# A change to a kernel

A Trainium2 kernel in Tile. Each change is traced through the code before it is run; then its result is given, and at the end why.

## The inputs

From the reference program:

~~~python
D_MODEL = 1024
BATCH = 1
SEQ = 512
DEPTH = 1
N_BRANCH = 4
MIX = D_MODEL // 4
ML_HEADS = 4
ML_DH = MIX // ML_HEADS
ML_CHUNK = 64
GLA_HEADS = 4
GLA_DH = MIX // GLA_HEADS
GLA_RANK = 16
GLA_TAU = 16.0
GLA_CHUNK = 16
CONF_WIDTH = 31
SC_WIDTH = 3
FFN_WIDTH = 3
FFN_HIDDEN = ((8 * D_MODEL // 3 + 255) // 256) * 256
EPS = 1e-6
IN_SPLITS = (
    ("ml_q", MIX), ("ml_k", MIX), ("ml_v", MIX), ("ml_o", MIX),
    ("ml_i", ML_HEADS), ("ml_f", ML_HEADS),
    ("gla_q", MIX), ("gla_k", MIX), ("gla_v", MIX), ("gla_r", MIX), ("gla_a", GLA_RANK),
    ("conf", 2 * MIX),
    ("sc", 3 * MIX),
    ("gate", N_BRANCH * D_MODEL),
)
IN_WIDTH = sum(w for _, w in IN_SPLITS)
POOL_WIDTH = D_MODEL // 2
POOL_GROUPS = 4
POOL_GROUP_DIM = POOL_WIDTH // POOL_GROUPS
POOL_WINDOWS = (2, 4, 8, 16)
N_HEADS = 8
HEAD_DIM = 64
ATTN_WIDTH = N_HEADS * HEAD_DIM
ROT_DIM = HEAD_DIM // 4
ROPE_THETA = 500000.0
IDX_HEADS = 8
IDX_DIM = 64
TOPK_MAX = 256
Q_BLOCK = 128
def setup_inputs(seed=0):
    out = dict(first_inputs(seed))
    for name, value in second_inputs(seed + 1).items():
        if name != "x":
            out[name + "_2"] = value
    return out
def setup_inputs(seed=0):
    import zlib
    import numpy as np
    out = dict(_drawn_inputs(seed))
    spreads = {}
    factors = {'tm_post_g': 3.066,
     'cm_post_g': 3.112,
     'ml_i_bias': 64.0,
     'ml_norm_g': 7.443,
     'gla_a_bias': 6.866,
     'gla_norm_g': 6.089,
     'conf_dw_b': 8.0,
     'conf_ln_g': 6.412,
     'conf_ln_b': 34.152,
     'conf_out_b': 25.09,
     'merge_gate_b': 8.0,
     'conv_b_2': 4.422,
     'norm_mix_g_2': 2.955,
     'norm_ffn_g_2': 3.384}
    for name, (base, spread) in spreads.items():
        noise = np.random.default_rng([zlib.crc32(name.encode()), seed]).standard_normal(out[name].shape)
        drawn = base * np.exp(spread * noise) if base else spread * noise
        out[name] = __import__('jax').numpy.asarray(drawn.astype(out[name].dtype))
    for name, factor in factors.items():
        out[name] = (out[name] * factor).astype(out[name].dtype)
    return out
~~~

## The kernel

This version passes the check below. Parts that the changes do not touch are left out, as marked.

~~~python
from contextlib import ExitStack
import numpy as np
import concourse.bass as bass
import concourse.tile as tile
from concourse import mybir
from concourse._compat import with_exitstack
F32 = mybir.dt.float32
F32R = mybir.dt.float32r
I32 = mybir.dt.int32
AF = mybir.ActivationFunctionType
ALU = mybir.AluOpType
AX = mybir.AxisListType
PSUM = bass.MemoryType.PSUM
S = 512
D = 1024
KT = D // 128
FF = 2816
KF = FF // 128
EPS = 1e-6
AHEAD = 400
HALVES = ((0, 256), (256, 512))
NEG = -1.0e30
FILL = -3.0e38
MARK = -3.4e38
VECS = [
    ("tm_pre_g", 8), ("tm_post_g", 8), ("cm_pre_g", 8), ("cm_post_g", 8), ("ada_b", 48), ("c", 8),
    ("if_bias", 1), ("ml_norm_g", 2), ("gla_a_bias", 2), ("gla_norm_g", 2),
    ("conf_dw_w", 62), ("conf_dw_b", 2), ("conf_ln_g", 2), ("conf_ln_b", 2), ("conf_out_b", 8),
    ("sc_dw_w", 6), ("merge_gate_b", 32), ("ffn_dw_w", 132),
    ("norm_mix_g_2", 8), ("pool_scale_2", 4), ("norm_ffn_g_2", 8), ("conv_w_2", 132), ("conv_b_2", 44),
]
VOFF = {}
_o = 0
for _n, _w in VECS:
    VOFF[_n] = _o
    _o += _w
VTOT = _o
VSTART = 88
MT1 = ["gq0", "gq1", "gk0", "gk1", "ifa", "ca0", "cg0", "ca1", "cg1", "gv0", "gv1",
       "mq0", "mq1", "mk0", "mk1", "mv0", "mv1", "gr0", "gr1", "mo0", "mo1",
       "sb0", "sc0", "sx0", "sb1", "sc1", "sx1"]
NST = 8
PP, P_Q, P_K, PV0, PV1, PG = 4, 3, 3, 8, 10, (0,0,0,0,0,12,12,12)
NF = 4
ADA_PE = (1,)
WSTEP = (1, 1, 1, 1, 1, 1, 1, 1)
XSTEP = (2, 2, 2, 2, 0, 0, 0, 0)
MT2 = ["ik", "iq0", "iq1", "iq2", "iq3", "p0", "p1", "p2", "p3", "v0", "v1", "v2", "v3",
       "q0", "q1", "q2", "q3", "k0", "k1", "k2", "k3"]
@with_exitstack
def block_kernel(ctx, tc, io, dbg=None):
    nc = tc.nc
    V, A, G, T = nc.vector, nc.scalar, nc.gpsimd, nc.tensor
    const = ctx.enter_context(tc.tile_pool(name="const", bufs=1))
    sm = ctx.enter_context(tc.tile_pool(name="sm", bufs=3))
    wr = ctx.enter_context(tc.tile_pool(name="wr", bufs=3))
    wh = ctx.enter_context(tc.tile_pool(name="wh", bufs=3))
    wl = ctx.enter_context(tc.tile_pool(name="wl", bufs=3))
    hp = ctx.enter_context(tc.tile_pool(name="hp", bufs=1))
    yp = ctx.enter_context(tc.tile_pool(name="yp", bufs=1))
    xp = ctx.enter_context(tc.tile_pool(name="xp", bufs=1))
    ps = ctx.enter_context(tc.tile_pool(name="ps", bufs=1, space=PSUM))
    PSB = {"acc": 3, "pa": 1, "pb": 1, "pc": 1, "tp": 2}
    def bank(tag):
        return ps.tile([128, 512], F32, tag=tag, name=tag, bufs=PSB[tag])
    vec = const.tile([128, VTOT], F32, name="vec")
    cst = const.tile([128, 129], F32, name="cst")
    ones = cst[:, 128:129]
    mod = const.tile([128, 48], F32, name="mod")
    gcols = const.tile([128, 4, 8], F32, name="gcols")
    G.memset(ones, 1.0)
    ident = cst[:, 0:128]
    def vcol(name, j):
        o = VOFF[name] + j
        return vec[:, o:o + 1]
    def vcols(name, n, j=0):
        o = VOFF[name] + j
        return vec[:, o:o + n]
    hmg, htap = vcols("merge_gate_b", 32), vcols("conf_dw_w", 62)
    hln_g, hln_b, hml_g, hgla_g = (vcols(n, 2) for n in ("conf_ln_g", "conf_ln_b", "ml_norm_g", "gla_norm_g"))
    def load_consts():
        nc.sync.dma_start(out=vec[:, VSTART:], in_=io["vec"][:, VSTART:])
        for t in (hmg, htap, hln_g, hln_b, hml_g, hgla_g):
            V.tensor_scalar(t, t, 0.5, None, op0=ALU.mult)
    def dump(name, ap):
        if dbg is not None and name in dbg:
            nc.sync.dma_start(out=dbg[name], in_=ap)
    floor = [0]
    def wraw(src, n=1024):
        raw = wr.tile([128, 1024], F32, tag="raw", name="raw")
        if src is not None:
            nc.sync.dma_start(out=raw[:, :n], in_=src)
        return raw[:, :n]
    def split(hi, lo, src):
        A.activation(hi, src, AF.Copy)
        V.tensor_sub(lo, src, hi.bitcast(F32))
    def wload(src, n=1024):
        with tc.high_priority(offset=max(1, min(AHEAD, tc.cur_priority - floor[0]))):
            raw = wraw(src, n)
            hi = wh.tile([128, 1024], F32R, tag="hi", name="hi")[:, :n]
            lo = wl.tile([128, 1024], F32R, tag="lo", name="lo")[:, :n]
            split(hi, lo, raw)
        return hi, lo
    def mm3(out, wh_, wl_, ah, al, start, stop):
        T.matmul(out, wh_, ah, start=start, stop=False)
        T.matmul(out, wh_, al, start=False, stop=False)
        T.matmul(out, wl_, ah, start=False, stop=stop)
    def gemm_w(acc, w, act, t0, t1, k0=0, k1=KT, last=KT):
        for k in range(k0, k1):
            sl = slice((k - k0) * 128, (k - k0 + 1) * 128)
            mm3(acc, w[0][:, sl], w[1][:, sl], act[0][:, k, t0:t1], act[1][:, k, t0:t1], k == 0, k == last - 1)
    def gemm(src, act):
        acc = bank("acc")
        gemm_w(acc, wload(src), act, 0, 512)
        return acc
    def gemm_t(srcs, act, out):
        kn = KT // len(srcs)
        n = 1024 // kn
        for i, src in enumerate(srcs):
            w = [t.rearrange("p (k n) -> p k n", n=n) for t in wload(src)]
            for b in range(4):
                t = slice(b * 128, (b + 1) * 128)
                for k in range(kn):
                    q = i * kn + k
                    ah, al = act[0][:, q, t], act[1][:, q, t]
                    for m, (a, x_) in enumerate(((ah, w[0]), (ah, w[1]), (al, w[0]))):
                        T.matmul(out[b], a, x_[:, k], start=(q == 0 and m == 0 and b * n % 512 == 0),
                                 stop=(q == KT - 1 and m == 2), skip_group_check=True)
    def hold(w, src):
        with tc.high_priority(offset=AHEAD):
            split(w[0], w[1], wraw(src))
        return w
    class Group:
        def __init__(self, srcs, slots, accs):
            n0 = len(srcs) - len(slots)
            self.accs = accs
            self.w = [wload(s) for s in srcs[:n0]]
            self.todo = list(zip(slots, srcs[n0:]))
            self.done = [[0, 0] for _ in srcs]
        def mm(self, m, k, half, act):
            t0, t1 = HALVES[half]
            sl = slice(k * 128, (k + 1) * 128)
            wh_, wl_ = self.w[m][0][:, sl], self.w[m][1][:, sl]
            a, ah, al = self.accs[m][:, t0:t1], act[0][:, k, t0:t1], act[1][:, k, t0:t1]
            for n, (w_, x_) in enumerate(((wh_, ah), (wh_, al), (wl_, ah))):
                T.matmul(a, w_, x_, start=(k == 0 and n == 0 and half == 0), stop=(k == KT - 1 and n == 2 and half == 1),
                         skip_group_check=True)
        def step(self, k, half, act, nlast=3):
            if self.todo:
                w, src = self.todo.pop(0)
                split(w[0], w[1], wraw(src))
                self.w.append(w)
            if half == 1 and KT - nlast <= k < KT - 1:
                return
            for m in range(len(self.w)):
                for q in range(self.done[m][half], k + 1):
                    self.mm(m, q, half, act)
                self.done[m][half] = k + 1
    def rsqrt(src, scale, n):
        s = sm.tile([128, 16], F32, tag="rs_s", name="rs_s")[:, :n]
        i = sm.tile([128, 16], I32, tag="rs_i", name="rs_i")[:, :n]
        y = sm.tile([128, 16], F32, tag="rs_y", name="rs_y")[:, :n]
        u = sm.tile([128, 16], F32, tag="rs_u", name="rs_u")[:, :n]
        V.tensor_scalar(s, src, scale, EPS, op0=ALU.mult, op1=ALU.add)
        V.tensor_scalar(i, s.bitcast(I32), 1, None, op0=ALU.logical_shift_right)
        V.tensor_scalar(y.bitcast(I32), i, -1, 0x5F3759DF, op0=ALU.mult, op1=ALU.add)
        if n <= 2:
            m = sm.tile([128, 2], F32, tag="rs_m", name="rs_m")[:, :n]
            V.tensor_scalar(m, src, -0.5 * scale, -0.5 * EPS, op0=ALU.mult, op1=ALU.add)
            for _ in range(3):
                for c in range(n):
                    yc, uc = y[:, c:c + 1], u[:, c:c + 1]
                    V.scalar_tensor_tensor(uc, yc, m[:, c:c + 1], yc, op0=ALU.mult, op1=ALU.mult)
                    V.scalar_tensor_tensor(yc, uc, 1.5, yc, op0=ALU.add, op1=ALU.mult)
            return y
        for _ in range(3):
            V.tensor_tensor(u, y, y, op=ALU.mult)
            V.scalar_tensor_tensor(u, u, -0.5, s, op0=ALU.mult, op1=ALU.mult)
            V.scalar_tensor_tensor(y, u, 1.5, y, op0=ALU.add, op1=ALU.mult)
        return y
    def colsum(out, parts, nb=4):
        for b in range(nb):
            for n, p in enumerate(parts):
                T.matmul(out[:, b:b + 1], p[:, b * 128:(b + 1) * 128], ones[:, 0:1], start=(n == 0),
                         stop=(n == len(parts) - 1))
    def rowcast(y, nb=4, rb=None):
        rb = bank("tp") if rb is None else rb
        for b in range(nb):
            T.transpose(rb[:, b * 128:(b + 1) * 128], y[:, b:b + 1].to_broadcast([128, 128]), ident)
        return rb
    def rowscale(parts, scale):
        pc = bank("tp")
        colsum(pc, parts)
        return rowcast(rsqrt(pc[:, 0:4], scale, 4))
    def accumulate(dst, x, tmp, first, **kw):
        A.activation(dst if first else tmp, x, AF.Square, **kw)
        if not first:
            V.tensor_tensor(dst, dst, tmp, op=ALU.add)
    def new_h():
        return (hp.tile([128, KT, 512], F32R, tag="hh", name="hh"),
                hp.tile([128, KT, 512], F32R, tag="hl", name="hl"))
    cb = const.tile([128, D], F32, name="cb")
    def ada(i):
        raw = wraw(io["ada"][i])
        V.scalar_tensor_tensor(raw, raw, 1.0, cb, op0=ALU.mult, op1=ALU.mult, accum_out=mod[:, i:i + 1])
        V.tensor_tensor(mod[:, i:i + 1], mod[:, i:i + 1], vcol("ada_b", i), op=ALU.add)
    def pre_gain(n, j, name):
        c = (8, 32)[n] + j
        V.scalar_tensor_tensor(gcols[:, 2 * n, j:j + 1], mod[:, c:c + 1], 1.0, vcol(name, j),
                               op0=ALU.add, op1=ALU.mult)
    def post_gain(n, j, name):
        c = (16, 40)[n] + j
        V.tensor_tensor(gcols[:, 2 * n + 1, j:j + 1], mod[:, c:c + 1], vcol(name, j), op=ALU.mult)
    class Post:
        def __init__(self, tmp, sums, x, y, gain):
            self.tmp, self.sums, self.x, self.y, self.gain = tmp, sums, x, y, gain
        def add(self, m, acc, t0=0, t1=512):
            n = t1 - t0
            s = [q[:, t0:t1] for q in self.sums]
            z, x, g = self.y[:, m, t0:t1], self.x[:, m, t0:t1], self.gain[:, m:m + 1]
            if m == 0:
                A.activation(s[0], acc, AF.Square)
# ... lines 223 to 236 left out
        def rows(self, t0, t1):
# ... lines 238 to 242 left out
            u = sm.tile([128, 4], F32, tag="pu", name="pu")[:, :nb]
# ... lines 244 to 254 left out
    s0 = const.tile([128, 4], F32, name="s0")
    half1 = ExitStack()
    sp4 = half1.enter_context(tc.tile_pool(name="sp4", bufs=4))
    def m4(name, dtype=F32):
        return sp4.tile([128, 1084], dtype, tag="m4", name=name)
    stage = ExitStack()
    qkp = stage.enter_context(tc.tile_pool(name="qkp", bufs=1))
    e3 = qkp.tile([128, 4, 2, 512], F32, tag="x3", name="e3")
    gq, gk = e3[:, 0], e3[:, 1]
    with tc.tile_pool(name="st", bufs=1) as st:
        def sraw(src):
            raw = st.tile([128, 1024], F32, tag="sraw", name="sraw", bufs=4)
            nc.sync.dma_start(out=raw, in_=src)
            return raw
        def ada_st(i):
            raw = sraw(io["ada"][i])
            V.scalar_tensor_tensor(raw, raw, 1.0, cb, op0=ALU.mult, op1=ALU.mult, accum_out=mod[:, i:i + 1])
        x0 = xp.tile([128, KT, 512], F32, tag="x", name="x0")
# ... lines 273 to 276 left out
        ccol = sm.tile([128, KT], F32, tag="ccol", name="ccol", bufs=1)
        A.activation(ccol, vcols("c", 8), AF.Silu)
        scb1 = sm.tile([128, KT], F32, tag="scb1", name="scb1", bufs=1)
        V.tensor_scalar(scb1, vcols("ada_b", 8, 8), 1.0, None, op0=ALU.add)
        wstf = [st.tile([128, NF, 1024], F32R, name=f"wst{n}") for n in range(2)]
        wst = [(wstf[0][:, m], wstf[1][:, m]) for m in range(NF)]
        wst += [(m4(f"whi{m}", F32R)[:, 0:1024], m4(f"wlo{m}", F32R)[:, 0:1024]) for m in range(NF, NST - 3)]
        accs = [bank(t) for t in ("acc", "acc", "acc", "pa", "pb", "pc", "tp")]
        done = [0] * NST
        ready = 0
        def steps(ms, act, j):
            for m in ms:
                for k in range(done[m], j + 1):
                    sl = slice(k * 128, (k + 1) * 128)
                    mm3(accs[m], wst[m][0][:, sl], wst[m][1][:, sl], act[0][:, k], act[1][:, k], k == 0, k == KT - 1)
                done[m] = j + 1
        ssx = st.tile([128, 512], F32, name="ssx")
        def xload(j):
            nc.sync.dma_start(out=x0[:, j], in_=io["xT"][:, j])
            sq = ssx if j == 0 else st.tile([128, 512], F32, tag="sq", name="sq", bufs=2)
            A.activation(sq, x0[:, j], AF.Square)
            if j:
                V.tensor_tensor(ssx, ssx, sq, op=ALU.add)
        nx = 0
        rx = None
        for j in range(KT):
# ... lines 303 to 318 left out
            if j not in (KT - 3, KT - 2):
                steps(range(min(ready, NF)), xg, j)
            if nx == KT and rx is None:
                pc = bank("tp")
                colsum(pc, [ssx])
# ... lines 324 to 326 left out
        for j in range(2):
            V.scalar_tensor_tensor(gq[:, j], accs[j], 0.125, rx, op0=ALU.mult, op1=ALU.mult)
        for j in range(2):
            V.tensor_tensor(gk[:, j], accs[2 + j], rx, op=ALU.mult)
        accs += [bank("acc") for _ in range(NST - 7)]
        load_consts()
        shp = bank("tp")
        for j in range(KT):
# ... lines 335 to 343 left out
            t = st.tile([128, 512], F32, tag="nt", name="nt", bufs=2)
# ... lines 345 to 349 left out
        shs = sm.tile([128, KT, 2], F32R, tag="sh", name="sh", bufs=1)
# ... lines 351 to 356 left out
        shr = st.tile([128, 512], F32, tag="nt", name="shr", bufs=2)[0:2]
# ... lines 358 to 361 left out
        shw = sm.tile([128, NF], F32, tag="shw", name="shw", bufs=1)
        V.tensor_reduce(shw, tp[:, 0:2 * NF].rearrange("p (m n) -> p m n", n=2), axis=AX.X, op=ALU.add)
        dump("h1", h[0].bitcast(F32))
    pend = dict(zip(MT1[NF:NST], accs[NF:]))
    floor[0] = tc.cur_priority
    with tc.tile_pool(name="p1", bufs=1) as p1:
        def t2(tag="tmp", bufs=3):
            return p1.tile([128, 512], F32, tag=tag, name=tag, bufs=bufs)
        def bo():
            return (p1.tile([128, 2, 512], F32R, tag="boh", name="boh", bufs=3),
                    p1.tile([128, 2, 512], F32R, tag="bol", name="bol", bufs=3))
        def acc_of(name):
            if name in pend:
                return pend.pop(name)
            return gemm(io["w1"][MT1.index(name)], h)
        def tok256(name):
            m = MT1.index(name + "0")
            out = [bank("acc").rearrange("p (b n) -> p b n", b=2) for _ in range(2)]
            gemm_t([io["w1"][m], io["w1"][m + 1]], h, [out[b // 2][:, b % 2] for b in range(4)])
            return out
        ifa = acc_of("ifa")
        rows = p1.tile([128, 4, 512], F32, tag="rows", name="rows")
# ... lines 384 to 398 left out
        e4 = p1.tile([128, 4, 2, 512], F32, tag="x4", name="e4")
        mq, mk, gv, go = (e4[:, n] for n in range(4))
        V.tensor_scalar(shw[:, 0:2], shw[:, 0:2], 0.125, None, op0=ALU.mult)
        u0 = m4("u0").rearrange("p (a b) -> p a b", a=2)
        G.memset(u0[:, :, 0:30], 0.0)
        cv = m4("cv")[:, 0:1024].rearrange("p (a b) -> p a b", a=2)
        for j in range(2):
            a = acc_of(f"ca{j}")
# ... lines 407 to 412 left out
        cx = p1.tile([128, 514], F32, name="cx")
        wa2 = p1.tile([128, 256], F32, name="wa2")
        nc.sync.dma_start(out=wa2[64:80], in_=io["gla_w_a2"])
        x1 = yp.tile([128, 4096], F32, tag="y", name="x1a")
        x2 = xp.tile([128, 4096], F32, tag="x", name="x2a")
# ... lines 418 to 431 left out
        fcol = p1.tile([128, 2, 16], F32, name="fcol")
# ... lines 433 to 462 left out
        def tokens(dst, src):
            tp = bank("tp")
            for b in range(4):
                T.transpose(tp[:, b * 128:(b + 1) * 128], src[:, b * 128:(b + 1) * 128], ident)
            A.activation(dst, tp.rearrange("p (b c) -> p b c", b=4) if dst.shape[1] == 4 else tp, AF.Copy)
# ... lines 468 to 474 left out
        for p in range(2):
# ... lines 476 to 500 left out
            for hh in range(2):
                r = slice(64 * hh, 64 * hh + 64)
                atp = bank(("pa", "pb")[hh])
                for b in range(4):
                    t = slice(b * 128, (b + 1) * 128)
                    T.matmul(atp[:, t], gk[r, p, t], gq[r, p, t])
                at = atz[hh]
                V.copy_predicated(at.rearrange("p b t -> p (b t)"), msk.bitcast(I32), atp)
                ats.append(at)
            o = bank("tp").rearrange("p (b c) -> p b c", b=4)
            for b in range(4):
                for hh in range(2):
                    T.matmul(o[:, b, hh * 64:hh * 64 + 64], ats[hh][:, b], gv[:, b, p * 128 + hh * 64:p * 128 + hh * 64 + 64],
                             start=(b == 0 and hh == 0), stop=False, skip_group_check=True)
                for c in range(4):
                    if b == 0 and c == 0:
                        continue
                    T.matmul(o[32 * c:32 * c + 32, b], gq[:, p, b * 128 + 32 * c:b * 128 + 32 * c + 32], sd[:, 4 * b + c],
                             start=False, stop=(b == 3 and c == 3), skip_group_check=True)
            sq = t2()
            A.activation(sq, o.rearrange("p b c -> p (b c)"), AF.Square)
            ss = sm.tile([128, 16], F32, tag="ss", name="ss")
# ... lines 523 to 534 left out
        mi = p1.tile([4, 4], F32, name="mi")
# ... lines 536 to 544 left out
        gs = p1.tile([4, 3], F32, name="gs")
# ... lines 546 to 562 left out
        dcol = p1.tile([128, 56], F32, name="dcol")
        A.activation(dcol[:, 0:40], tp[:, 0:40], AF.Copy)
        A.activation(dcol[:, 40:56], tp[:, 40:56], AF.Exp, scale=-1.0)
        mvt = m4("mv")[:, 0:1040]
        mv = mvt.rearrange("p (b h v) -> p b h v", b=4, h=4)
        G.memset(mv[:, :, :, 64:65], 1.0)
        for n, o in enumerate(tok256("mv")):
            A.activation(mv[:, 2 * n:2 * n + 2, :, 0:64], o.rearrange("p b (h v) -> p b h v", h=4), AF.Copy)
        num = m4("num")[:, 0:1040].rearrange("p (b h v) -> p b h v", b=4, h=4)
        joff = [0, 512, 896, 1152]
        for hd in range(4):
# ... lines 574 to 598 left out
        rd = sm.tile([128, 16], F32, tag="rd", name="rd")
# ... lines 600 to 605 left out
        ss = sm.tile([128, 16], F32, tag="ss", name="ss")
# ... lines 607 to 658 left out
        def conf_conv():
            for j in range(2):
                V.tensor_scalar(cv[:, j], u0[:, j, 0:512], htap[:, j:j + 1], vcol("conf_dw_b", j),
                                op0=ALU.mult, op1=ALU.add)
                for k in range(1, 31):
                    V.scalar_tensor_tensor(cv[:, j], u0[:, j, k:k + 512], htap[:, 2 * k + j:2 * k + j + 1], cv[:, j],
                                           op0=ALU.mult, op1=ALU.add)
# ... lines 666 to 687 left out
        ones256 = p1.tile([128, 128], F32, name="ones256")
        G.memset(ones256, 1.0 / 256.0)
        conf_conv()
        mrg = yp.tile([128, KT, 512], F32, tag="y", name="mrg")
# ... lines 692 to 694 left out
        for bi, b in enumerate(order):
            if bi == 3:
                mh = (p1.tile([128, KT, 512], F32R, tag="x4", name="mhh"),
                      qkp.tile([128, KT, 512], F32R, tag="x3", name="mhl"))
            yw = None
            for m in range(KT):
                if bi == 2 and m == 4:
                    br[2] = conf_norm()
                gt = gemm(io["wg"][b * KT + m], h)
# ... lines 704 to 731 left out
        x = xp.tile([128, KT, 512], F32, tag="x", name="x")
        for j in range(KT):
            nc.sync.dma_start(out=x[:, j], in_=io["xT"][:, j])
        y = yp.tile([128, KT, 512], F32, tag="y", name="y1")
        post = Post(t2, [t2("th", 3) for _ in range(3)], x, y, gcols[:, 1])
        NA = 4
# ... lines 738 to 740 left out
        for m in range(KT - NA, KT):
            if m == KT - NA:
                a = p1.tile([128, 2, 1024], F32R, tag="rows", name="hw")
# ... lines 744 to 757 left out
    def btmp():
        nbt[0] += 1
        return cb[:, nbt[0] % 4 * 256:nbt[0] % 4 * 256 + 256]
    def advance(x, y, r1, j, t0, t1):
        t = btmp()
        V.tensor_tensor(t, y[:, j, t0:t1], r1, op=ALU.mult)
        V.tensor_tensor(x[:, j, t0:t1], x[:, j, t0:t1], t, op=ALU.add)
    def normed(x, j, g, rb, sh, h, t0, t1):
        t = btmp()
        hi, lo = h[0][:, j, t0:t1], h[1][:, j, t0:t1]
        V.scalar_tensor_tensor(t, x[:, j, t0:t1], g, rb, op0=ALU.mult, op1=ALU.mult)
        if sh is None:
            split(hi, lo, t)
        else:
            A.activation(hi, t, AF.Identity, bias=sh)
            V.scalar_tensor_tensor(lo, t, sh, hi.bitcast(F32), op0=ALU.add, op1=ALU.subtract)
    ACC6 = ("acc", "acc", "acc", "pa", "pb", "pc")
    class Act:
        def __init__(self, make):
            self.make, self.tiles = make, {}
        def tile(self, n):
            if n not in self.tiles:
                self.tiles[n] = self.make(n)
            return self.tiles[n]
        def __getitem__(self, i):
            p, k, *t = i
            return self.tile(k // 2)[(p, k % 2, *t)]
    def ffn_act(pool, shared=()):
        def make(name):
            def f(n):
                if n in shared:
                    return m4(f"{name}{n}", F32R)[:, 0:1024].rearrange("p (k t) -> p k t", k=2)
                return pool.tile([128, 2, 512], F32R, name=f"{name}{n}")
            return f
        act = Act(make("act_h")), Act(make("act_l"))
        for a in act:
            for n in range(KF // 2):
                if n not in shared:
                    a.tile(n)
        return act
    def late(act, n):
        return [tuple(a.tile(m).rearrange("p k t -> p (k t)") for a in act) for m in range(8, 8 - n, -1)]
    def ffn_up(pool_t, up, act, h, first, taps, bias):
        for m in range(KF):
            e = []
            for s in range(2):
                i = s * KF + m
                acc = first[2 * m + s] if 2 * m + s < len(first) else gemm(up[2 * m + s], h)
                t = pool_t()
                if bias is None:
                    A.activation(t, acc, AF.Copy, scale=vcol(taps, 88 + i))
                else:
                    A.activation(t, acc, AF.Identity, scale=vcol(taps, 88 + i), bias=vcol(bias, i))
                V.scalar_tensor_tensor(t[:, 1:512], acc[:, 0:511], vcol(taps, 44 + i), t[:, 1:512],
                                       op0=ALU.mult, op1=ALU.add)
                V.scalar_tensor_tensor(t[:, 2:512], acc[:, 0:510], vcol(taps, i), t[:, 2:512],
                                       op0=ALU.mult, op1=ALU.add)
                e.append(t)
            A.activation(e[0], e[0], AF.Silu)
            V.tensor_tensor(e[0], e[0], e[1], op=ALU.mult)
            split(act[0][:, m], act[1][:, m], e[0])
    kcut = [(0, 8), (8, 16), (16, 22)]
    with tc.tile_pool(name="f1", bufs=1) as f1:
        def fe():
            return f1.tile([128, 512], F32, tag="ffe", name="ffe", bufs=5)
        act = ffn_act(f1, (9, 10))
        first = [bank(t) for t in ACC6]
        grp = Group([io["up1"][m] for m in range(6)], [(m4("g1h", F32R)[:, 0:1024], m4("g1l", F32R)[:, 0:1024]) for _ in range(2)] + late(act, 1), first)
        h = new_h()
        for n, (t0, t1) in enumerate(HALVES):
            for j in range(KT):
                advance(x, y, rbs[n][0], j, t0, t1)
                normed(x, j, gcols[:, 2, j:j + 1], rbs[n][1], mod[:, 24 + j:25 + j], h, t0, t1)
                grp.step(j, n, h)
        dump("x1", x)
        ffn_up(fe, io["up1"], act, h, first, "ffn_dw_w", None)
        y = yp.tile([128, KT, 512], F32, tag="y", name="y2")
        sums = [fe() for _ in range(3)]
        post = Post(fe, sums, x, y, gcols[:, 3])
        NB = 2
        def down(m, acc, t0, t1):
            for a, b in kcut:
                w = wload(io["dn1"][m][:, a * 128:b * 128], (b - a) * 128)
                gemm_w(acc, w, act, t0, t1, a, b, KF)
        for m in range(KT - NB):
            acc = bank("acc")
            down(m, acc, 0, 512)
            post.add(m, acc)
        rbs = []
        for t0, t1 in HALVES:
            for m in range(KT - NB, KT):
                acc = bank("acc")[:, 0:t1 - t0]
                down(m, acc, t0, t1)
                post.add(m, acc, t0, t1)
            rbs.append(post.rows(t0, t1))
        dump("y2", y)
    half1.close()
    with tc.tile_pool(name="p2", bufs=1) as p2:
        def t2(tag="tmp", bufs=4):
            return p2.tile([128, 512], F32, tag=tag, name=tag, bufs=bufs)
        cs = p2.tile([128, 2, 512], F32, tag="cs", name="cs")
        cos, sin = cs[:, 0], cs[:, 1]
        rc = p2.tile([128, 16], F32, name="rc")
        nc.sync.dma_start(out=cos, in_=io["cos"])
        nc.sync.dma_start(out=sin, in_=io["sin"])
        nc.sync.dma_start(out=rc, in_=io["rc"])
        sth = p2.tile([128, 4, 1024], F32R, tag="e1", name="sth")
        stl = p2.tile([128, 4, 1024], F32R, tag="e2", name="stl")
        first2 = [bank(t) for t in ACC6]
        grp = Group([io["w2"][m] for m in range(6)], [(sth[:, m], stl[:, m]) for m in range(3)], first2)
        h = new_h()
        for n, (t0, t1) in enumerate(HALVES):
            for j in range(KT):
                advance(x, y, rbs[n][0], j, t0, t1)
                normed(x, j, vcol("norm_mix_g_2", j), rbs[n][1], None, h, t0, t1)
                grp.step(j, n, h)
        dump("x2", x)
        e2 = p2.tile([128, 8, 512], F32, tag="e2", name="e2")
        vs = e2[:, 0:4]
        swap = list(range(8, 16)) + list(range(8)) + list(range(16, 32))
        def proj(name):
            m = MT2.index(name)
            return first2[m] if m < 6 else gemm(io["w2"][m], h)
        def rope(x, n=128):
            w = t2()
            V.stream_shuffle(w[:n], x, swap)
            V.tensor_tensor(x, x, cos[:n], op=ALU.mult)
            V.tensor_tensor(w[:n], w[:n], sin[:n], op=ALU.mult)
            V.tensor_tensor(x, x, w[:n], op=ALU.add)
        def stack(dst, x, e):
            r, r2 = slice(64 * e, 64 * e + 64), slice(64 - 64 * e, 128 - 64 * e)
            A.activation(dst[r], x[r], AF.Copy)
            V.tensor_sub(dst[r2], x[r], dst[r].bitcast(F32))
        ik = t2()
        iw = p2.tile([128, 512], F32, tag="iw", name="iw")
        acc = proj("ik")
        A.activation(iw[64:72], acc[64:72], AF.Copy)
        A.activation(ik[0:64], acc[0:64], AF.Copy)
        rope(ik[0:64], 64)
        ikk = p2.tile([128, 2, 512], F32R, tag="qa", name="ikk")
        for e in range(2):
            r = slice(64 * e, 64 * e + 64)
            A.activation(ikk[r, 0], ik[0:64], AF.Copy)
            V.tensor_sub(ikk[r, 1], ik[0:64], ikk[0:64, 0].bitcast(F32))
        tp = bank("tp")
        for b in range(1, 4):
            T.transpose(tp[:, 8 * b:8 * b + 8], iw[64:72, b * 128:(b + 1) * 128], ident[64:72, 64:72])
        wq = p2.tile([128, 32], F32, name="wq")
        A.activation(wq[:, 8:32], tp[:, 8:32], AF.Copy, scale=8.0 ** -0.5)
        iq = p2.tile([128, 8, 512], F32R, tag="e1", name="iq")
        for j in range(4):
            t = t2()
            A.activation(t, proj(f"iq{j}"), AF.Copy)
            rope(t)
            stack(iq[:, 2 * j], t, 0)
            stack(iq[:, 2 * j + 1], t, 1)
        moff = [0, 128, 384, 768]
        mb = p2.tile([128, 1280], F32, name="mb")
        G.memset(mb[:, 0:128], 0.0)
        G.affine_select(mb[:, 0:128], mb[:, 0:128], pattern=[[-1, 128]], base=0, channel_multiplier=1,
                        compare_op=ALU.is_ge, fill=NEG)
        bg = []
        def pump(n):
            for _ in range(min(n, len(bg))):
                bg.pop(0)()
        def topk_round(wk):
            m8 = sm.tile([128, 8], F32, tag="m8", name="m8")
            V.max(m8, wk)
            V.match_replace(wk, m8, wk, MARK)
        def score(b, hd):
            n = (b + 1) * 128
            wk = mb[:, moff[b]:moff[b] + n]
            r = slice(64 * (hd % 2), 64 * (hd % 2) + 64)
            t = slice(b * 128, (b + 1) * 128)
            sp = bank(("pa", "pb")[hd % 2])
            T.matmul(sp[:, :n], iq[:, hd, t], ikk[:, 0, :n], start=True, stop=False)
# ... lines 934 to 949 left out
        pw = p2.tile([128, 4, 128], F32, tag="iw", name="pw")
        nc.sync.dma_start(out=pw, in_=io["pw"])
        ub = p2.tile([128, 2, 528], F32, tag="ub", name="ub")
        G.memset(ub[:, :, 0:16], 0.0)
        mixl = p2.tile([128, 4, 512], F32R, tag="mixl", name="mixl")
        mixh = []
        def pool_w(g, d):
            pp = bank("tp")
            T.matmul(pp, pw[:, g], d)
            if g == 0:
                mixh.append(p2.tile([128, 4, 512], F32R, tag="iq", name="mixh"))
            A.activation(mixh[0][:, g], pp, AF.Copy, scale=vcol("pool_scale_2", g))
            V.scalar_tensor_tensor(mixl[:, g], pp, vcol("pool_scale_2", g), mixh[0][:, g].bitcast(F32),
                                   op0=ALU.mult, op1=ALU.subtract)
        todo = []
        for g in range(4):
            acc = proj(f"p{g}")
            if len(todo) > 1:
                todo.pop(0)()
            u = t2()
            A.activation(u, acc, AF.Copy)
# ... lines 971 to 983 left out
            V.scalar_tensor_tensor(sm_[:, w - 1:], sm_[:, w - 1:], 1.0 / w, u[:, w - 1:], op0=ALU.mult, op1=ALU.subtract)
            todo.append(lambda g=g, d=sm_: pool_w(g, d))
            pump(PP)
        vb = [bank(t) for t in ("acc", "acc", "pc", "tp")]
        m = MT2.index("v0")
        pump(PV0)
        gemm_t([io["w2"][m + n] for n in range(4)], h, vb)
        for b in range(4):
            A.activation(vs[:, b], vb[b], AF.Copy)
        for f in todo:
            f()
        pump(PV1)
        e1 = p2.tile([128, 2, 4, 512], F32, tag="e1", name="e1")
# ... lines 997 to 1003 left out
        mrg = yp.tile([128, KT, 512], F32, tag="y", name="mrg2")
        def gate(i):
            gt = gemm(io["wg2"][i], h)
            th = t2("th", 2)
            A.activation(th, gt, AF.Tanh, scale=0.5)
            return th
        def out4(src, m, w, b):
            if m % 2 == 0:
                w[0] = wload(src[m // 2])
            y = bank("acc")
            for k in range(4):
                o = ((m % 2) * 4 + k) * 128
                mm3(y, w[0][0][:, o:o + 128], w[0][1][:, o:o + 128], b[0][:, k], b[1][:, k], k == 0, k == 3)
            return y
        oh = p2.tile([128, 4, 512], F32R, tag="oh", name="oh")
        ol = p2.tile([128, 4, 512], F32R, tag="ol", name="ol")
        ob = {}
        def pair(j):
            if j % 2:
                qa = p2.tile([128, 2, 512], F32R, tag="qa", name="qa1")
                kl = p2.tile([128, 512], F32R, tag="iw", name="kl1")
            else:
                qa = p2.tile([128, 2, 528], F32R, tag="ub", name="qa0")
                kl = p2.tile([128, 512], F32R, tag="ik", name="kl0")
# ... lines 1028 to 1037 left out
        def head(b, j, e):
# ... lines 1039 to 1047 left out
            mn = sm.tile([128, 1], F32, tag="mn", name="mn")
            sm1 = sm.tile([128, 1], F32, tag="sm1", name="sm1")
            V.tensor_tensor_reduce(out=z, in0=sp[:, :n], in1=mb[:, moff[b]:moff[b] + n], op0=ALU.add, op1=ALU.min,
                                   scale=-0.125, scalar=3.0e38, accum_out=mn)
            A.activation(z, z, AF.Exp, scale=-1.0, bias=mn, accum_out=sm1)
            V.reciprocal(sm1, sm1)
            V.tensor_scalar(z, z, sm1, None, op0=ALU.mult)
            tp = bank("tp")
            for i in range(b + 1):
                T.transpose(tp[:, i * 128:(i + 1) * 128], z[:, i * 128:(i + 1) * 128], ident)
            pT = e2[:, 6 + e]
            A.activation(pT[:, :n], tp[:, :n], AF.Copy)
            for i in range(b + 1):
                T.matmul(o[r, t], vs[:, i, j * 128 + 64 * e:j * 128 + 64 * e + 64], pT[:, i * 128:(i + 1) * 128],
                         start=(i == 0), stop=(i == b))
            if b == 3 and e == 1:
                A.activation(oh[:, j], o, AF.Copy)
                V.tensor_sub(ol[:, j], o, oh[:, j].bitcast(F32))
        for j in range(4):
            bg.append(lambda j=j: pair(j))
            bg += [lambda b=b, j=j, e=e: head(b, j, e) for b in range(4) for e in range(2)]
        w = [None]
        for m in range(KT):
            th = gate(m)
            y = out4(io["wpp"], m, w, (mixh[0], mixl))
            V.scalar_tensor_tensor(mrg[:, m], th, 1.0, y, op0=ALU.add, op1=ALU.mult)
            pump(PG[m])
        pump(len(bg))
        dump("oh", oh.bitcast(F32))
        mh = (p2.tile([128, KT, 512], F32R, tag="e1", name="mh2"), p2.tile([128, KT, 512], F32R, tag="e2", name="ml2"))
        for m in range(KT):
            th = gate(KT + m)
            y = out4(io["wap"], m, w, (oh, ol))
            V.scalar_tensor_tensor(th, th, 1.0, y, op0=ALU.add, op1=ALU.mult)
            V.tensor_tensor(mrg[:, m], mrg[:, m], th, op=ALU.add)
            A.activation(mh[0][:, m], mrg[:, m], AF.Copy, scale=0.5)
            V.scalar_tensor_tensor(mh[1][:, m], mrg[:, m], 0.5, mh[0][:, m].bitcast(F32),
                                   op0=ALU.mult, op1=ALU.subtract)
        sx = p2.tile([128, 512], F32, tag="iw", name="sx")
        NC = 4
        def xadd(m, acc, t0, t1):
            xs = x[:, m, t0:t1]
            V.tensor_tensor(xs, xs, acc, op=ALU.add)
            sq = t2()[:, 0:t1 - t0]
            A.activation(sx if m == 0 else sq, xs, AF.Square)
            if m:
                V.tensor_tensor(sx[:, t0:t1], sx[:, t0:t1], sq, op=ALU.add)
        for m in range(KT - NC):
            xadd(m, gemm(io["wo2"][m], mh), 0, 512)
        hw = [p2.tile([128, 2, 1024], F32R, tag=t, name="hw" + t) for t in ("oh", "ol", "iq", "mixl")]
        held = [hold((hw[0][:, i], hw[1][:, i]) if i < 2 else (hw[2][:, i - 2], hw[3][:, i - 2]), io["wo2"][KT - NC + i])
                for i in range(NC)]
        rbs = []
        for t0, t1 in HALVES:
            for i in range(NC):
                acc = bank("acc")[:, 0:t1 - t0]
                gemm_w(acc, held[i], mh, t0, t1)
                xadd(KT - NC + i, acc, t0, t1)
            pc = bank("tp")
            colsum(pc, [sx[:, t0:t1]], 2)
            rbs.append(rowcast(rsqrt(pc[:, 0:2], 1.0 / D, 2), 2)[:, 0:256])
        dump("x3", x)
    with tc.tile_pool(name="f2", bufs=1) as f2:
        def fe():
            return f2.tile([128, 512], F32, tag="ffe", name="ffe", bufs=5)
        act = ffn_act(f2)
        first = [bank(t) for t in ACC6]
        grp = Group([io["up2"][m] for m in range(6)], late(act, 3), first)
        h = new_h()
        for n, (t0, t1) in enumerate(HALVES):
            for j in range(KT):
                normed(x, j, vcol("norm_ffn_g_2", j), rbs[n], None, h, t0, t1)
                grp.step(j, n, h)
        ffn_up(fe, io["up2"], act, h, first, "conv_w_2", "conv_b_2")
        gf = cb
        nc.sync.dma_start(out=gf, in_=io["gfin"].broadcast_to([128, D]))
        xt = yp.tile([128, 4, D], F32, tag="y", name="xt")
        for b in range(4):
            for jh in range(2):
                tp = bank("tp")
                for j in range(4):
                    T.transpose(tp[:, j * 128:(j + 1) * 128], x[:, jh * 4 + j, b * 128:(b + 1) * 128], ident)
                A.activation(xt[:, b, jh * 512:(jh + 1) * 512], tp, AF.Copy)
        LAST, HELD = 6, 4
        accs = [bank(t) for t in ("acc", "acc", "acc", "pa", "pb", "pc", "tp", "tp")]
        wts = {}
        lh, ll = new_h()
        lh = lh.rearrange("p a b -> p (a b)").rearrange("p (k n) -> p k n", k=HELD)
        ll = ll.rearrange("p a b -> p (a b)").rearrange("p (k n) -> p k n", k=HELD)
        def out_mm(k, b, n0, n1, hi, lo):
            t = slice(b * 128, (b + 1) * 128)
            o = accs[2 * b + n0 // 512][:, n0 % 512:n0 % 512 + n1 - n0]
            for i, (a, w) in enumerate(((0, hi), (0, lo), (1, hi))):
                T.matmul(o, act[a][:, k, t], w[:, n0:n1], start=(k == 0 and i == 0), stop=(k == KF - 1 and i == 2),
                         skip_group_check=True)
        for k in range(KF - LAST):
            hi, lo = wload(io["dn2"][k])
            for b in range(4):
                for nh in range(2):
                    out_mm(k, b, nh * 512, nh * 512 + 512, hi, lo)
        lw = [hold((lh[:, i], ll[:, i]), io["dn2"][KF - LAST + i]) for i in range(HELD)]
        lw += [wload(io["dn2"][k]) for k in range(KF - LAST + HELD, KF)]
        for b in range(4):
            ss = sm.tile([128, 4], F32, tag="fs", name="fs")
            for nh in range(2):
                n = slice(nh * 512, nh * 512 + 512)
                for i in range(LAST):
                    out_mm(KF - LAST + i, b, nh * 512, nh * 512 + 512, *lw[i])
                xs = xt[:, b, n]
                V.tensor_tensor(xs, xs, accs[2 * b + nh], op=ALU.add)
                sq = fe()
                A.activation(sq, xs, AF.Square, accum_out=ss[:, nh:nh + 1])
                if nh == 0:
                    V.tensor_tensor(xs, xs, gf[:, n], op=ALU.mult)
            V.tensor_tensor(ss[:, 0:1], ss[:, 0:1], ss[:, 1:2], op=ALU.add)
            r = rsqrt(ss[:, 0:1], 1.0 / D, 1)
            for nh in range(2):
                n = slice(nh * 512, nh * 512 + 512)
                if nh:
                    V.scalar_tensor_tensor(xt[:, b, n], xt[:, b, n], r, gf[:, n], op0=ALU.mult, op1=ALU.mult)
                else:
                    A.activation(xt[:, b, n], xt[:, b, n], AF.Copy, scale=r)
                nc.sync.dma_start(out=io["out"][b * 128:(b + 1) * 128, n], in_=xt[:, b, n])
def _tiles(w):
    k, m = w.shape
    return np.ascontiguousarray(w.reshape(k // 128, 128, m // 128, 128).transpose(2, 1, 0, 3)).reshape(m // 128, 128, k)
def _cols(v):
    v = np.asarray(v)
    return v.reshape(-1, 128).T
def _wide(w):
    n = w.shape[1]
    kn = 1024 // n
    return w.reshape(KT // kn, kn, 128, n).transpose(0, 2, 1, 3).reshape(KT // kn, 128, 1024)
def host_arrays(i):
# ... lines 1182 to 1219 left out
    def up(w):
        t = _tiles(w)
        return np.ascontiguousarray(t.reshape(2, KF, 128, D).transpose(1, 0, 2, 3).reshape(2 * KF, 128, D))
    a["up1"] = up(i["ffn_w_up"][0])
    a["dn1"] = _tiles(i["ffn_w_down"][0])
    v = np.zeros((128, VTOT), f)
    def put(n, t):
        v[:, VOFF[n]:VOFF[n] + t.shape[1]] = t
# ... lines 1228 to 1239 left out
    for n in MT2:
# ... lines 1241 to 1246 left out
        cols.append(t)
    a["w2"] = _tiles(np.concatenate(cols, 1))
    m = MT2.index("v0")
    a["w2"][m:m + 4] = _wide(w[:, 1536:2048])
    a["wg2"] = _tiles(w[:, 2632:])
    def four(w):
        return np.ascontiguousarray(w.reshape(4, 128, 4, 2, 128).transpose(2, 1, 3, 0, 4)).reshape(4, 128, 1024)
    a["wpp"] = four(i["w_pool_proj_2"][0])
    a["wap"] = four(i["w_attn_proj_2"][0])
    a["wo2"] = _tiles(i["w_out_2"][0])
    a["up2"] = up(i["w_up_2"][0])
    a["dn2"] = np.ascontiguousarray(i["w_down_2"][0]).reshape(KF, 128, D)
    a["pw"] = np.ascontiguousarray(i["pool_w_2"][0].transpose(1, 0, 2))
# ... lines 1260 to 1262 left out
    a["gmask"] = np.ascontiguousarray(np.tile(((s_ // 32 == t_ // 32) & (s_ <= t_)).astype(f), (1, 4)))
    half = 8
    inv = (1.0 / (f(500000.0) ** (np.arange(half, dtype=f) * f(2.0) / f(16)))).astype(f)
    ang = np.arange(S, dtype=f)[None, :] * inv[:, None]
    cos, sin = np.ones((128, S), f), np.zeros((128, S), f)
# ... lines 1268 to 1274 left out
def kernel(**inputs):
# ... lines 1276 to 1278 left out
    arrays, io = {}, {}
    for name, a in host_arrays(inputs).items():
        arrays[f"in_{name}_dram"] = a
        io[name] = nc.dram_tensor(f"in_{name}_dram", a.shape, mybir.dt.from_np(a.dtype), kind="ExternalInput").ap()
    io["out"] = nc.dram_tensor("out_0_dram", (S, D), F32, kind="ExternalOutput").ap()
# ... lines 1284 to 1288 left out
~~~

## The check

Each version is built for the chip and then run in the instruction-level simulator with its race detector on. The run must end, and the outputs must be finite and agree with the reference within bounds. A version can fail by a data race, a semaphore race, a deadlock, NaN or inf, wrong values, a read of memory that it has not written, or a refusal by the build. The simulator fills memory that was never written with NaN and refuses most reads of bytes that still belong to an earlier tile. Tile gives a tile its slot at its first write; tiles of one tag take their slots in the order in which the code first writes them, while other ready work may be reordered; a deadlock over slots is found when the kernel is built. The race detector takes semaphore waits and drains, with what follows from them, as order. Queue order serves between TensorE's matmuls and transposes, except in the row-tile case below; on another engine it does not order a compute instruction's write after an earlier compute instruction's read, whatever the distance. It also counts as data races, when nothing orders them, two engines on one PSUM bank and 32-partition quadrant, reads included; two matmuls from different row tiles of one tiling mode into one bank and quadrant; and two Pool instructions in which different Q7 cores both read or both write the same 16 partitions, the cores being counted from each operand's start partition. A wait on an engine's compute instruction covers its earlier compute instructions. Most reads of SBUF or PSUM bytes last written under another tensor's name are refused, padding included.

## Change 1, to the kernel above

~~~diff
--- before.py
+++ after.py
@@ -40,6 +40,9 @@
        "mq0", "mq1", "mk0", "mk1", "mv0", "mv1", "gr0", "gr1", "mo0", "mo1",
        "sb0", "sc0", "sx0", "sb1", "sc1", "sx1"]
 NST = 8
+AT1 = (0, 1, 8)
+AT2 = (0, 1, 2)
+AT3 = (0, 1, 2)
 PP, P_Q, P_K, PV0, PV1, PG = 4, 3, 3, 8, 10, (0,0,0,0,0,12,12,12)
 NF = 4
 ADA_PE = (1,)
@@ -131,8 +134,9 @@
             split(w[0], w[1], wraw(src))
         return w
     class Group:
-        def __init__(self, srcs, slots, accs):
+        def __init__(self, srcs, slots, accs, at):
             n0 = len(srcs) - len(slots)
+            self.at = list(at)
             self.accs = accs
             self.w = [wload(s) for s in srcs[:n0]]
             self.todo = list(zip(slots, srcs[n0:]))
@@ -146,7 +150,8 @@
                 T.matmul(a, w_, x_, start=(k == 0 and n == 0 and half == 0), stop=(k == KT - 1 and n == 2 and half == 1),
                          skip_group_check=True)
         def step(self, k, half, act, nlast=3):
-            if self.todo:
+            while self.at and self.at[0] <= half * KT + k:
+                self.at.pop(0)
                 w, src = self.todo.pop(0)
                 split(w[0], w[1], wraw(src))
                 self.w.append(w)
@@ -822,7 +827,7 @@
             return f1.tile([128, 512], F32, tag="ffe", name="ffe", bufs=5)
         act = ffn_act(f1, (9, 10))
         first = [bank(t) for t in ACC6]
-        grp = Group([io["up1"][m] for m in range(6)], [(m4("g1h", F32R)[:, 0:1024], m4("g1l", F32R)[:, 0:1024]) for _ in range(2)] + late(act, 1), first)
+        grp = Group([io["up1"][m] for m in range(6)], [(m4("g1h", F32R)[:, 0:1024], m4("g1l", F32R)[:, 0:1024]) for _ in range(2)] + late(act, 1), first, AT1)
         h = new_h()
         for n, (t0, t1) in enumerate(HALVES):
             for j in range(KT):
@@ -864,7 +869,7 @@
         sth = p2.tile([128, 4, 1024], F32R, tag="e1", name="sth")
         stl = p2.tile([128, 4, 1024], F32R, tag="e2", name="stl")
         first2 = [bank(t) for t in ACC6]
-        grp = Group([io["w2"][m] for m in range(6)], [(sth[:, m], stl[:, m]) for m in range(3)], first2)
+        grp = Group([io["w2"][m] for m in range(6)], [(sth[:, m], stl[:, m]) for m in range(3)], first2, AT2)
         h = new_h()
         for n, (t0, t1) in enumerate(HALVES):
             for j in range(KT):
@@ -1112,7 +1117,7 @@
             return f2.tile([128, 512], F32, tag="ffe", name="ffe", bufs=5)
         act = ffn_act(f2)
         first = [bank(t) for t in ACC6]
-        grp = Group([io["up2"][m] for m in range(6)], late(act, 3), first)
+        grp = Group([io["up2"][m] for m in range(6)], late(act, 3), first, AT3)
         h = new_h()
         for n, (t0, t1) in enumerate(HALVES):
             for j in range(KT):
~~~

### Trace

1. The hunks, in order.
 - Constants: `AT1 = (0, 1, 8)`, `AT2 = (0, 1, 2)` and `AT3 = (0, 1, 2)` are added. No memory is touched.
 - `Group.__init__` takes `at` and keeps `self.at = list(at)`.
 - `Group.step`: `if self.todo:` becomes `while self.at and self.at[0] <= half * KT + k:`, with a pop from `at` ahead of the pop from `todo`. This decides when the late `split` runs, into the slots, through the `raw` tag of `wr`.
 - The f1 group gets `AT1`. Its slots are two `m4` pairs and `late(act, 1)`. Its accumulators are the banks of ACC6.
 - The p2 group gets `AT2`, with slots in `sth` and `stl`.
 - The f2 group gets `AT3`, with slots `late(act, 3)`.

2. Lengths. In f1, `srcs` has 6 entries and `slots` has 2 + 1 = 3, so n0 = 3 and `todo` holds 3. `AT1` also has 3 entries, so `self.todo.pop(0)` never meets an empty list. In p2 there are three slots against three entries of `AT2`. In f2, `late(act, 3)` runs `range(8, 5, -1)`, which is 3 slots against `AT3`. No index runs out, and `list(at)` copies the tuple, so nothing is shared between groups.

3. p2 and f2 by hand. Step index `half * KT + k` with KT = 8.
 - At half 0, k = 0: `at[0]` = 0 <= 0, one pop; then `at[0]` = 1 > 0 stops the loop.
 - At k = 1: 1 <= 1, one pop.
 - At k = 2: 2 <= 2, one pop.
 - From k = 3 on, `at` is empty.
 The old code popped once at each of k = 0, 1 and 2. The instruction streams are therefore the same in these two groups, and no wait moves.

4. f1, half 0. At k = 0 the first `m4` pair is split and appended, so `len(self.w)` becomes 4. At k = 1 the second makes it 5. At k = 2 the index is 2 and `at[0]` is 8, so nothing pops. The same holds to k = 7 (index 7). Throughout half 0, `for m in range(len(self.w))` runs m = 0..4 at most.
 For m = 3 the trip at k = 0 runs q = 0 and sets `done[3][0] = 1`. For m = 4 the trip at k = 1 runs q in range(0, 2), so q = 0 and 1, and `done[4][0] = 2`. By k = 7, `done[m][0]` is 8 for m = 0..4. `done[5]` is still `[0, 0]`.

5. f1, half 1. At k = 0 the index is 1 * 8 + 0 = 8, so `8 <= 8` pops the third entry. The split writes act tile 8, high and low, and `len(self.w)` becomes 6. The early return needs `5 <= k < 7`, so it is not taken. For m = 5 the loop is `for q in range(self.done[m][half], k + 1)` with half = 1, i.e. range(0, 1): only `self.mm(5, 0, 1, act)`.
 Question: does anything catch up half 0 for m = 5? `done[m][half]` is indexed by the current half alone, `mm` takes `half` from the argument, and the caller loops `for n, (t0, t1) in enumerate(HALVES)` with `grp.step(j, n, h)`, never returning to n = 0. The trips at k = 1..4 add q = 1..4 in half 1, k = 5 and 6 return, and k = 7 runs q = 5, 6, 7. So `done[5]` ends as `[0, 8]`: columns 0..255 of `accs[5]` get no matmul at all.

6. The start flag for m = 5. In `mm`, `start=(k == 0 and n == 0 and half == 0)`. With half = 1 it is False on every matmul into `accs[5]`. For m = 0..4 the half-0 start clears the whole bank's bits and half 1 finds them clear in its own columns. The Trainium skill, on PSUM, says that a matmul without the first flag adds where the written bit is set and overwrites where it is clear, and that the bits persist from earlier matmuls. `accs[5]` is `bank("pc")`, one buffer, which held `accs[5]` of the first stage, written through `mm3` over columns 0..511 with `start` at k = 0. Those matmuls set the bits on all of the bank's columns, and copying the result out does not clear them. Later users of `pc` in p1 may lie in left-out lines, but any start clears the bits only until its group writes its own columns. So the half-1 columns may add onto an earlier tile's data; what state the bank was left in cannot be settled from the printed lines.

7. The reader. `first` goes to `ffn_up`, where `acc = first[2 * m + s] if 2 * m + s < len(first)`. With m = 2 and s = 1 the index is 5, so `first[5]` is taken rather than a fresh `gemm`. Then `A.activation(t, acc, AF.Copy, scale=vcol(taps, 88 + i))` reads all 512 columns, since `bias` is None for f1. Columns 0..255 of this tile were never written. The physical bank carries bytes of the earlier `pc` tile there, and the simulator refuses most reads of bytes that belong to an earlier tile, this activation's among them. Bytes never written at all would come under the same failure kind. No line between the group and `ffn_up` writes `first[5]`.

8. Remaining places in f1. The late slot is act tile 8, which covers k = 16 and 17. `ffn_up` writes it at m = 16, through `split(act[0][:, m], ...)`, long after the group's matmuls with weight 5; Tile orders that write after the reads. The split at index 8 uses a `raw` buffer out of three, and its readers are that split's two instructions, so no slot cycle shows: it waits only on earlier loads. `g1h` and `g1l` use the `m4` tag as before, and no pool grows.
 A row-tile clash does not arise, since every operand spans 128 partitions. Question: could a race come first? The activation reads bank `pc` after the half-1 matmuls it depends on, so the semaphores cover that pair.

9. Weighing. The certain fault is that half 0 of the sixth accumulator in f1 is never computed, while `ffn_up` reads it in full. The startless half-1 accumulation touches the same bank and could meet stale bytes earlier; if it reads an earlier tile's partial sums, that is again a read of another tile's data. Should the simulator let the stale PSUM bytes through, the outcome would be wrong finite values, which ranks second. The forecast is a refusal over unwritten or foreign bytes in the `pc` bank, on every schedule.

Verdict before the run: it reads memory that it has not written, or goes out of bounds (chance of passing: 2 in 100).

### Result

The version read memory that it had not written, or went out of bounds.

~~~text
RuntimeError: Attempt to read data for psum tensor pc_4188 (id: 164) accessed memory that's potentially conflicting with
  - pc_2881 (line 68, id: 116)
~~~

## Trying a fix

Steps 5 and 7 found this: half 0 of `first[5]` is never computed. That bank is `pc_4188` (id 164); the conflicting older tile is `pc_2881` (id 116), whose line 68 is the `ps.tile` call in `bank`. A weight joining in half 1 must first run half 0.

~~~diff
--- before.py
+++ after.py
@@ -159,7 +159,9 @@
                 return
             for m in range(len(self.w)):
-                for q in range(self.done[m][half], k + 1):
-                    self.mm(m, q, half, act)
-                self.done[m][half] = k + 1
+                for p in range(half + 1):
+                    end = k + 1 if p == half else KT
+                    for q in range(self.done[m][p], end):
+                        self.mm(m, q, p, act)
+                    self.done[m][p] = end
     def rsqrt(src, scale, n):
         s = sm.tile([128, 16], F32, tag="rs_s", name="rs_s")[:, :n]
~~~

At index 8 the sixth weight runs q = 0 to 7 of half 0, beginning with the start flag, then q = 0 of half 1, so all 512 columns are written and old bits cleared. Other weights hold `done[m][0]` = 8 and add nothing. `AT1` stays as changed and no tile grows. The remaining risk is a slot wait around the later `raw` load, which seems small because the tag keeps its code order. Chance of passing: 93 in 100.

The patched version passed the check.

The run confirms that issuing the missing half 0 before half 1 cures the fault; the patched version was not run on a chip. It does not show which instruction made the refused read. The patch adds no wait of its own. `AT1` stays whole, and the late weight's half 0 is issued at index 8, ahead of its half 1. No second printed place needs mending, since `AT2` and `AT3` finish within half 0.

## Why change 1 failed

Catch-up has to cover every half that passed before a weight joined, and, unless the PSUM region was first set to 0 by a memset, the start flag has to be on the first matmul into the bank. In the failing version `step` caught up only in the half it was called for, while `start` needs `half == 0`. A weight that joined in half 1 therefore had neither.

Before the change, `if self.todo:` emptied the list by k = 2 of half 0, so every weight joined while half 0 was still being made up.

A chip would be harmed too: by the code, half of that up-projection tile is never computed and `ffn_up` uses stale PSUM contents.

The trace in hindsight. The trace's forecast was right, by the real cause. Step 5 decided it, and the recount agrees (k = 0..4, then 5, 6, 7 at k = 7). Step 7's index 5 for m = 2, s = 1 also holds.

Step 8 is false in "it waits only on earlier loads": a `raw` slot is freed by its accessors, including the earlier `A.activation(hi, src, AF.Copy)` and `V.tensor_sub`. The finding does not depend on it.

Step 6 left the bank's bit state open because of left-out lines. The result confirms another `pc` tile's data there, but not which instruction read it: likely a startless half-1 matmul that accumulates, or the activation in `ffn_up`. In the patched version the half-1 matmuls still carry no start flag, but half 0 with its start is issued ahead of them.

To carry over. When a change delays an operand's arrival in a loop that does its catch-up per half, check that an arrival in a later half still makes up the earlier halves, and that the matmul carrying the start flag is issued ahead of the others into that bank.
